# A change to a kernel

A Trainium2 kernel in raw Bass. Each change is traced through the code before it is run; then its result is given, and at the end why.

## The inputs

From the reference program:

~~~python
D_MODEL = 1024
BATCH = 1
SEQ = 256
DEPTH = 2
CTX_LEN = 256
GRID_W = 64
NORM_EPS = 1e-6
HY_WIDTH = 1024
HY_SHORT = 3
HY_EMB = 33
HY_BANDS = (HY_EMB - 1) // 2
HY_HIDDEN = 64
HY_TARGET = 1e-2
HY_SHORT_DECAY_PCT = 0.3
HY_LONG_DECAY_PCT = 1.5
ATT_HEADS = 8
ATT_KV_HEADS = 2
HEAD_DIM = 128
ATT_WIDTH = ATT_HEADS * HEAD_DIM
Q_BLOCK = 128
ROPE_THETA = 10000.0
EVEN_MIX = HY_WIDTH + ATT_WIDTH
EVEN_SPLITS = (3 * HY_WIDTH, HY_WIDTH, ATT_WIDTH, ATT_KV_HEADS * HEAD_DIM, ATT_KV_HEADS * HEAD_DIM, ATT_WIDTH)
EVEN_IN = sum(EVEN_SPLITS)
ML_HEADS = 8
ML_QK = 128
ML_V = 256
ML_WIDTH = ML_HEADS * ML_V
ML_CHUNK = 64
ML_SHORT = 3
ODD_SPLITS = (ML_HEADS * ML_QK, ML_HEADS * ML_QK, ML_WIDTH, ML_WIDTH, ML_WIDTH, 4 * ML_HEADS)
ODD_IN = sum(ODD_SPLITS)
N_EVEN = (DEPTH + 1) // 2
N_ODD = DEPTH // 2
MLA_HEADS = 8
MLA_Q_RANK = 256
MLA_KV_RANK = 128
MLA_NOPE = 64
MLA_ROPE = 32
MLA_V = 64
MOBA_HEADS = 8
MOBA_HEAD_DIM = 64
MOBA_BLOCK = 256
MOBA_TOPK = 3
RET_HEADS = 4
def setup_inputs(seed=0):
    out = dict(first_inputs(seed))
    for name, value in second_inputs(seed + 1).items():
        if name != "x":
            out[name + "_2"] = value
    return out
def setup_inputs(seed=0):
    import zlib
    import numpy as np
    out = dict(_drawn_inputs(seed))
    spreads = {}
    factors = {'g_post': 2.942,
     'e_conv_b': 4.243,
     'e_filt_freq': 6.403,
     'e_q_norm': 8.0,
     'e_k_norm': 8.0,
     'o_conv_b': 8.0,
     'o_head_norm': 3.843,
     'attn_norm_2': 3.288,
     'mla_q_norm_2': 8.0,
     'mla_kv_norm_2': 6.817,
     'ret_gn_w_2': 8.0,
     'ret_gn_b_2': 8.0,
     'final_norm_2': 7.47,
     'mlp_norm_2': 8.0}
    for name, (base, spread) in spreads.items():
        noise = np.random.default_rng([zlib.crc32(name.encode()), seed]).standard_normal(out[name].shape)
        drawn = base * np.exp(spread * noise) if base else spread * noise
        out[name] = jnp.asarray(drawn.astype(out[name].dtype))
    for name, factor in factors.items():
        out[name] = (out[name] * factor).astype(out[name].dtype)
    return out
~~~

## The kernel

This version passes the check below. Parts that the changes do not touch are left out, as marked.

~~~python
from contextlib import ExitStack, contextmanager
import math
import numpy as np
import concourse.bass as bass
from concourse import mybir
ALU = mybir.AluOpType
ACT = mybir.ActivationFunctionType
AX = mybir.AxisListType
F32 = mybir.dt.float32
F32R = mybir.dt.float32r
P = 128
D = 1024
KC = D // P
SEQ = 256
NT = 2 * SEQ // P
# ... lines 16 to 29 left out
BANK = 512
# ... lines 31 to 48 left out
class Chain:
    def __init__(self, sem):
        self.sem, self.n = sem, 0
# ... lines 52 to 55 left out
class Core:
    def __init__(self, nc, a, ctx):
# ... lines 58 to 62 left out
        self.cols = sb("cols", [P, NCOL])
        self.ident = sb("ident", [P, P])
# ... lines 65 to 69 left out
        self.ps = ctx.enter_context(nc.psum_tensor("psum", [P, 8, BANK], F32))
        keep = lambda name: ctx.enter_context(nc.semaphore(name))
# ... lines 72 to 78 left out
    def lasting(self, name):
        return self.ctx.enter_context(self.nc.semaphore(name))
# ... lines 81 to 88 left out
    def phase(self):
        old, self.old = self.old, self.fresh
        self.fresh = ([], ExitStack())
        with self.nc.Block() as block:
            if old[0]:
                @block.gpsimd
                def _(pool):
# ... lines 96 to 100 left out
        at = COL_AT[name] + i
        return self.cols[:, at:at + n]
class Split:
    def __init__(self, nc, c, name, shape):
        self.nc = nc
        self.lead = c.enter_context(nc.sbuf_tensor(name + "_lead", shape, F32R))
        self.rest = c.enter_context(nc.sbuf_tensor(name + "_rest", shape, F32R))
# ... lines 108 to 113 left out
class Joined(Split):
    def __init__(self, nc, c, name, shape):
        self.nc = nc
        self.pair = c.enter_context(nc.sbuf_tensor(name + "_pair", [shape[0], 2] + shape[1:], F32R))
        self.lead, self.rest = self.pair[:, 0], self.pair[:, 1]
# ... lines 119 to 127 left out
def weight_stream(a):
    halves, units, first = [], [], {}
# ... lines 130 to 137 left out
    def cols(name, w, starts, width=BANK, chunks=None):
# ... lines 139 to 148 left out
    def rows(name, w):
# ... lines 150 to 157 left out
    chunks = [(0, 4), (0, 5), (1, 0), (1, 1), (1, 2), (1, 3)]
# ... lines 159 to 174 left out
    for h, at in ((early, 0), (early, 1), (len(halves), 0), (len(halves), 1)):
# ... lines 176 to 205 left out
class Stream:
    RAW, BUF = 4, 4
    def __init__(self, core, keep):
        self.core = core
        self.halves, self.units, self.first = weight_stream(core.a)
# ... lines 211 to 217 left out
        for u, (h, _, _, _, _) in enumerate(self.units):
# ... lines 219 to 221 left out
        self.steps, self.before, self.signalled, self.held = {}, [0], 0, {}
# ... lines 223 to 242 left out
    def raw(self, u):
        h, at, k, n, _ = self.units[u]
        return self.slot(h)[:, at:at + k * n]
    def at(self, u):
        _, _, k, n, _ = self.units[u]
# ... lines 248 to 260 left out
    def parts(self, pe, u):
        pe.wait_ge(self.rest_ready, self.split_no[u] + 1)
        _, _, k, _, _ = self.units[u]
# ... lines 264 to 268 left out
        at = next(steps, None)
# ... lines 270 to 274 left out
        at = next(now[2], None)
# ... lines 276 to 279 left out
def run_stages(core, stages):
    nc = core.nc
    with core.phase() as block:
        @block.tensor
        def _(pe):
            merge(pe, [p for s in stages for p in s.tensor])
        @block.vector
        def _(dve):
            merge(dve, [p for s in stages for p in s.vector])
        @block.scalar
        def _(act):
            merge(act, [p for s in stages for p in s.scalar])
        @block.gpsimd
        def _(pool):
            merge(pool, [p for s in stages for p in s.gpsimd])
        @block.sync
        def _(sp):
            merge(sp, [p for s in stages for p in s.sync])
class Feed(Stage):
    def __init__(self, core, denses, raws=(), prime=None, offsets=(0.02, 0.3, 0.5), late=None, floor=None, rests_later=(), leads_later=()):
        self.core, self.raws, self.prime, self.offsets, self.rests_later, self.leads_later = core, raws, prime, offsets, dict(rests_later), dict(leads_later)
        late = late or (len(core.stream.units), 0)
        self.uses = sorted((u, at + (late[1] if u >= late[0] else 0)) for d in denses for it in d.items for u, at in zip(it.units, it.at))
        for u0, least in floor or ():
            self.uses = [(u, max(at, least) if u >= u0 else at) for u, at in self.uses]
        self.vector, self.scalar, self.sync = (self.rests,), (self.leads,), (self.loads,)
# ... lines 306 to 310 left out
        for u, at in self.uses:
            yield w.split_no[u] + w.BUF - 1, at
    def leads(self, act):
        for i, at in self.ahead():
# ... lines 315 to 317 left out
        for i, at in self.ahead():
# ... lines 319 to 321 left out
        w, free = self.core.stream, []
        for i, at in self.ahead():
# ... lines 324 to 330 left out
        for h, at, sem, value in sorted(free, key=lambda z: z[0]):
# ... lines 332 to 335 left out
class Item:
    def __init__(self, units, at, groups, src, act=None, dve=None, k0=0, ready=None, ready_k=None, first=0, joined=False, hold=2, sooner=0.0):
        self.units, self.at, self.groups, self.src, self.act, self.dve, self.k0, self.ready = units, at, groups, src, act, dve, k0, ready
        self.ready_k, self.first, self.joined, self.hold, self.sooner = ready_k, first, joined, hold, sooner
# ... lines 340 to 347 left out
class Dense(Stage):
    def __init__(self, core, tag, items, banks, free=None, outs_ready=None, prior=None):
        self.core, self.items, self.banks, self.free, self.outs_ready, self.prior = core, items, banks, free, outs_ready, prior
# ... lines 351 to 353 left out
        for it in items:
# ... lines 355 to 360 left out
            for g in range(G):
                self.last_step.append((it.units[-1], g - G + 1 - (it.hold - 1) * (g < it.first)))
                by_act, by_dve = bool(it.act and it.act(g)), bool(it.dve and it.dve(g))
# ... lines 364 to 434 left out
        for n, it, g, src, at in self.outs():
# ... lines 436 to 441 left out
    def dve_outs(self, dve):
        for n, it, g, src, at in self.outs():
            if self.way[n][1]:
                yield at + (0.25 if self.way[n][0] else 0)
                if self.dves[n] == 1 and self.outs_ready:
                    self.outs_ready(dve)
                dve.wait_ge(self.core.stream.chunk, self.product_at(n))
                if self.way[n][0]:
# ... lines 450 to 457 stand in the diff
        self.x_ready, self.squares = s("x_ready") if added else None, s("squares")
        self.meaned, self.rooted = (None, None) if squared else (s("meaned"), s("rooted"))
        self.rec_ready, self.turned, self.lead_out, self.ready = s("rec_ready"), s("turned"), s("lead_out"), s("h_ready")
        self.tensor, self.vector, self.scalar = (self.turn,), (self.adds, self.stats, self.rests), (self.roots, self.leads)
    def wait_ready(self, pe, q):
# ... lines 463 to 465 left out
    def place(self, k):
        if self.second is None:
            return self.t0 + 0.5 + 0.1 * k
        return self.t0 - 0.55 + 0.01 * k if k < 4 else self.second + 0.01 * k
    def adds(self, dve):
        if self.added:
            for n in range(2 * LT):
                yield self.t0 if self.second is None else self.t0 + (-1.0, -0.9, -0.3, -0.02)[n]
                add_bank(self.core, dve, self.added, n, self.x_ready)
    def stats(self, dve):
        core, nc, st = self.core, self.core.nc, self.scratch
        yield self.t0 + 2.0
        if self.added:
            dve.wait_ge(self.x_ready, 4)
        elif self.x_in:
            self.x_in(dve)
        core.dve_chain(dve, nc.vector.tensor_tensor_reduce(st["sq"][:, 1, :], core.x[:, 1, :], core.x[:, 1, :], 1.0 / D, EPS,
                                                           ALU.mult, ALU.add, st["mean"][:, 1:2]))
        dve.wait_ge(self.squares, 1)
        last = nc.vector.tensor_scalar(st["mean"][:, 0:1], st["ssq"], 1.0 / D, EPS, ALU.mult, ALU.add)
        if self.squared:
# ... lines 487 to 493 left out
    def roots(self, act):
        nc, st = self.core.nc, self.scratch
        yield self.t0 + 1.9
        if self.added:
            act.wait_ge(self.x_ready, 4)
        elif self.x_in:
            self.x_in(act)
        nc.scalar.activation(st["sq"][:, 0, :], self.core.x[:, 0, :], ACT.Square, accum_out=st["ssq"]).then_inc(self.squares, 1)
        if self.squared:
            return
        yield self.t0 + 2.9
        act.wait_ge(self.meaned, 1)
        nc.scalar.activation(st["root"], st["mean"], ACT.Sqrt).then_inc(self.rooted, 1)
    def turn(self, pe):
# ... lines 508 to 513 stand in the diff
                self.x_in(pe, k)
            if self.free:
                self.free(pe, k)
            for t in range(LT):
                at = k % 2 * SEQ + t * P
                mm = nc.tensor.transpose(ps[:, self.banks[k // 2], at:at + P], x[:, t, k * P:(k + 1) * P], self.core.ident[:])
# ... lines 520 to 522 left out
    def leads(self, act):
        nc = self.core.nc
        for k in range(KC):
            yield self.place(k) + 0.1
            act.wait_ge(self.turned, k - k % 2 + 2)
            nc.scalar.activation(self.into.lead[:, k, 0:SEQ], self.half(k), ACT.Identity,
                                 scale=self.gain(k)).then_inc(self.lead_out, 1)
    def rests(self, dve):
        nc = self.core.nc
        for k in range(KC):
            yield self.place(k) + (0.15 if self.second is None or k < 2 else 0.6 if k < 4 else 0.2)
            dve.wait_ge(self.lead_out, k - k % 2 + 2)
            nc.vector.scalar_tensor_tensor(out=self.into.rest[:, k, 0:SEQ], in0=self.half(k),
                                           scalar=self.gain(k), in1=self.into.lead[:, k, 0:SEQ].bitcast(F32),
                                           op0=ALU.mult, op1=ALU.subtract).then_inc(self.ready, 1)
def add_bank(core, dve, added, n, x_ready):
    nc, (banks, product_at, times) = core.nc, added
# ... lines 540 to 542 left out
    if times is None:
        nc.vector.tensor_tensor(xs, xs, core.ps[:, banks[n], :], ALU.add).then_inc(x_ready, 1)
    else:
        nc.vector.scalar_tensor_tensor(out=xs, in0=core.ps[:, banks[n], :], scalar=times[:, t:t + 1], in1=xs,
                                       op0=ALU.mult, op1=ALU.add).then_inc(x_ready, 1)
class Turn(Stage):
    def __init__(self, core, tag, blocks, times, banks, act=None, dve=None, ready=None, free=None, lags=(0.3, 0.6)):
        self.core, self.blocks, self.times, self.banks, self.act, self.dve, self.lags = core, blocks, times, banks, act, dve, lags
        self.ready, self.free = ready, free
        by_act, by_dve = [bool(act and act(n)) for n in range(len(blocks))], [bool(dve and dve(n)) for n in range(len(blocks))]
        self.turned = core.sem(tag + "turned")
        self.act_out = core.sem(tag + "act_out") if any(by_act) else None
        self.dve_out = core.sem(tag + "dve_out") if any(by_dve) else None
        self.way = list(zip(by_act, by_dve))
        self.acts = [sum(by_act[:n + 1]) for n in range(len(blocks))]
        self.dves = [sum(by_dve[:n + 1]) for n in range(len(blocks))]
        self.tensor, self.vector, self.scalar = (self.turns,), (self.dve_outs,), (self.act_outs,)
# ... lines 560 to 569 left out
    def bank(self, n, w):
# ... lines 571 to 573 left out
        nc, ps = self.core.nc, self.core.ps
# ... lines 575 to 586 left out
    def act_outs(self, act):
        for n, ins in enumerate(self.blocks):
            if self.way[n][0]:
                yield self.times[n] + self.lags[0]
                act.wait_ge(self.turned, n + 1)
                self.act(n)(act, self.bank(n, len(ins) * ins[0].shape[0])).then_inc(self.act_out, 1)
    def dve_outs(self, dve):
        for n, ins in enumerate(self.blocks):
            if self.way[n][1]:
# ... lines 596 to 599 left out
                self.dve(n)(dve, self.bank(n, len(ins) * ins[0].shape[0])).then_inc(self.dve_out, 1)
def row_bcast(a, name):
    at, n = ROW_AT[name]
    return a["rows"][at:at + n].partition_broadcast(P)
class FirstRoom:
    def __init__(self, core):
# ... lines 606 to 621 left out
class Filter(Stage):
    STEP = math.pi / (2 * SEQ)
    def __init__(self, core, room, banks, layers_at, taps_at, times, sums_at, last_at):
        self.core, self.room, self.banks, self.layers_at, self.taps_at, self.times, self.sums_at, self.last_at = core, room, banks, layers_at, taps_at, times, sums_at, last_at
# ... lines 626 to 646 left out
    def fetch(self, eng):
# ... lines 648 to 651 left out
        for i in range(2):
            rows = dft[i * SEQ:(i + 1) * SEQ, :].rearrange("(p e) n -> p (e n)", e=2).rearrange("p (q n) -> p q n", q=4)
            eng.dma_start(self.room.tabs[:, 2 * i:2 * i + 2].rearrange("p e h n -> p (e h) n"), rows[:, :, 0:P]).then_inc(self.dft_in, 16)
# ... lines 655 to 657 left out
        nc, ps = self.core.nc, self.core.ps
# ... lines 659 to 672 left out
    def bank(self, way, n):
# ... lines 674 to 685 left out
        core, nc, hd, link = self.core, self.core.nc, self.hd, self.core.dve_chain
# ... lines 687 to 756 left out
    def spectra(self, pe):
        for n, j, f in self.pieces():
# ... lines 759 to 765 left out
            for i in range(2):
                mm = self.core.nc.tensor.matmul(self.bank(1, n), self.room.tabs[:, 2 * i + e, h, :], self.filt[:, 2 * i + e, j * BANK:(j + 1) * BANK], start=(i == 0), stop=(i == 1))
# ... lines 768 to 779 left out
    def outs(self, dve):
        for n, j, f in self.pieces():
            yield self.times[n] + 1.2
            dve.wait_ge(self.F_done, n + 1)
            self.core.nc.vector.tensor_copy(self.room.F[:, f, j * BANK:(j + 1) * BANK], self.bank(1, n)).then_inc(self.F_out, 1)
# ... lines 785 to 788 left out
    def ends(self, dve):
        nc, F, link = self.core.nc, self.room.F, self.core.dve_chain
        for i, (dst, even, odd, op) in enumerate(((4, 0, 1, ALU.subtract), (0, 0, 1, ALU.add), (1, 2, 3, ALU.subtract), (2, 2, 3, ALU.add))):
            yield self.last_at + 0.4 * i
            if i == 0:
                dve.wait_ge(self.F_out, 8)
# ... lines 795 to 802 stand in the diff
        self.turn_at = turn_at or [at[2 * i + 1] + lags[1] for i in range(len(chunks))]
        self.copy_at = copy_at or [at[2 * i + 1] + lags[0] for i in range(len(chunks))]
        self.take_at = take_at or [z + lags[2] - lags[1] for z in self.turn_at]
        for u in units:
            core.stream.uses(u, 1)
        s = lambda n: core.sem(tag + n)
        self.rows_out, self.spread, self.summed = s("rows_out"), s("spread"), s("summed")
        self.mod_ready = s("mod_ready") if any(j < 4 for _, j in chunks) else None
        self.columns = core.small[:, 216:248]
        self.gate_i = max([i for i, z in enumerate(chunks) if z[1] == 5], default=len(chunks))
        self.gate_layer = chunks[self.gate_i][0] if self.gate_i < len(chunks) else None
        self.tensor, self.vector, self.scalar = (self.sums, self.turns), (self.dve_copies, self.takes), (self.copies,)
    def sums(self, pe):
        nc, ps, w, cond = self.core.nc, self.core.ps, self.core.stream, self.room.cond
        B = len(self.banks)
        for n, u in enumerate(self.units):
            i, r = n // 2, n % 2
            yield self.at[n]
            if n == 0:
# ... lines 822 to 827 stand in the diff
                mm = nc.tensor.matmul(ps[32 * c:32 * c + 32, self.banks[i % B], :], cond[:, 4 * r + c, :], z[:, c, :], start=(r == 0), stop=(r == 1))
            w.mark(mm, w.done_at(u))
    def copies(self, act):
        w = self.core.stream
        for i in range(len(self.chunks)):
            if i not in self.by_dve:
                yield self.copy_at[i]
                act.wait_ge(w.chunk, w.done_at(self.units[2 * i + 1]))
                if i >= len(self.rows):
                    act.wait_ge(self.spread, i - len(self.rows) + 1)
                self.core.nc.scalar.activation(self.rows[i % len(self.rows)], self.core.ps[:, self.banks[i % len(self.banks)], :], ACT.Copy).then_inc(self.rows_out, 1)
    def dve_copies(self, dve):
        w = self.core.stream
        for i in self.by_dve:
            yield self.copy_at[i]
            dve.wait_ge(w.chunk, w.done_at(self.units[2 * i + 1]))
            if i >= len(self.rows):
                dve.wait_ge(self.spread, i - len(self.rows) + 1)
            self.core.nc.vector.tensor_copy(self.rows[i % len(self.rows)], self.core.ps[:, self.banks[i % len(self.banks)], :]).then_inc(self.rows_out, 1)
# ... lines 847 to 850 left out
    def rows_at(self):
        return self.turn_at[self.gate_i] + 0.7
    def turns(self, pe):
        nc, ps, bank = self.core.nc, self.core.ps, self.spread_bank[0]
        for i, (l, j) in enumerate(self.chunks):
# ... lines 856 to 864 left out
            if i == self.gate_i:
# ... lines 866 to 868 left out
                nc.tensor.transpose(ps[0:KC * n, bank, 0:P], self.core.gate[:, 32 + KC * g:32 + KC * (g + n)], self.core.ident[:]).then_inc(self.spread, 1)
    def takes(self, dve):
        core, nc, ps, link = self.core, self.core.nc, self.core.ps, self.core.dve_chain
        for i, (l, j) in enumerate(self.chunks):
# ... lines 873 to 877 left out
            if i == self.gate_i:
# ... lines 879 to 881 left out
                nc.vector.tensor_copy(self.gate_out, ps[0:KC * (2 - l), self.spread_bank[0], 0:P]).then_inc(self.summed, 1)
# ... lines 883 to 892 left out
    def gate_columns(self, dve, l):
        core, nc = self.core, self.core.nc
        dve.wait_ge(self.summed, self.gate_i + 1)
        sums = core.gate[:, 56:72].rearrange("p (k s) -> p k s", s=2)
        bias, gain = core.gate[:, KC * l:KC * l + KC], core.gate[:, KC * (2 + l):KC * (3 + l)]
# ... lines 898 to 902 left out
class GateConstants(Stage):
    def __init__(self, core, rows, bank, at, loaded, free):
        self.core, self.rows, self.bank, self.at, self.loaded, self.free = core, rows, bank, at, loaded, free
        self.turned = core.sem("gc_turned")
        self.tensor, self.vector = (self.turns,), (self.outs,)
    def turns(self, pe):
# ... lines 909 to 911 left out
        self.core.nc.tensor.transpose(self.core.ps[:, self.bank, 0:4 * KC], self.rows, self.core.ident[0:4 * KC, 0:4 * KC]).then_inc(self.turned, 1)
# ... lines 913 to 916 left out
class Enter(Stage):
    def __init__(self, core, room, filt, mods):
        self.core, self.room, self.filt, self.mods = core, room, filt, mods
        self.turn_at = [-11.1, -10.8, -9.2, -8.9, -2.8, -2.5, -0.9, -0.6]
        self.idle = [(-24.5, 7), (-23.2, 10)]
        s = lambda n: core.sem("in_" + n)
        self.consts, self.x_in, self.cond_ready = s("consts"), (s("x"), s("ctx")), s("cond")
        self.squares, self.meaned, self.rooted, self.scaled = s("squares"), s("meaned"), s("rooted"), s("scaled")
        self.turned, self.h_out, self.ready = s("turned"), s("h_out"), s("h_ready")
        st = core.small
        self.ssq, self.mean, self.root, self.rec = (st[:, 4 * i:4 * i + 4] for i in range(4))
# ... lines 928 to 931 left out
    def load(self, sp):
        core, a = self.core, self.core.a
# ... lines 934 to 938 left out
        for i, (name, at) in enumerate((("x", 0), ("ctx", LT))):
            sp.dma_start(core.x[:, at:at + LT, :], a[name][0].rearrange("(t p) d -> p t d", p=P)).then_inc(self.x_in[i], 16)
    def begin(self, act):
        core, a = self.core, self.core.a
        yield -60
        act.dma_start(core.cols[:], a["cols"]).then_inc(self.consts, 16)
        act.dma_start(core.ident[:], a["ident"]).then_inc(self.consts, 16)
        act.wait_ge(self.consts, 32)
    def busy(self, pe):
        for at, n in self.idle:
# ... lines 949 to 957 left out
    def conds(self, act):
# ... lines 959 to 964 left out
    def stats(self, act):
        core, nc = self.core, self.core.nc
        for t in range(NT):
            yield -16.0 + 0.05 * t
            act.wait_ge(self.x_in[t // LT], 16)
# ... lines 970 to 974 left out
    def norms(self, dve):
        core, nc = self.core, self.core.nc
        yield -14.95
        dve.wait_ge(self.squares, 1)
        nc.vector.tensor_scalar(self.mean, self.ssq, 1.0 / D, EPS, ALU.mult, ALU.add).then_inc(self.meaned, 1)
# ... lines 980 to 984 left out
    def turns(self, pe):
        nc, ps, x = self.core.nc, self.core.ps, self.core.x
        for k in range(KC):
# ... lines 988 to 990 left out
            if k >= 2:
                pe.wait_ge(self.h_out, 2 * k - 2)
# ... lines 993 to 995 left out
    def leads(self, act):
        nc, ps, mod = self.core.nc, self.core.ps, self.core.mod
        for k in range(KC):
# ... lines 999 to 1004 left out
            for s in range(2):
                nc.scalar.activation(self.h32[:, k % 2, s * SEQ:(s + 1) * SEQ], ps[:, 6 + k % 2, s * SEQ:(s + 1) * SEQ], ACT.Identity,
                                     scale=mod[:, 0, 1, k, s:s + 1], bias=mod[:, 0, 0, k, s:s + 1]).then_inc(self.h_out, 1)
    def rests(self, dve):
        core, h = self.core, self.room.h
        for k in range(KC):
            yield self.turn_at[k] + 0.3
            dve.wait_ge(self.h_out, 2 * k + 2)
# ... lines 1013 to 1016 left out
class Rotary(Stage):
    def __init__(self, core, room, dense, kv_done, q_done, at):
        self.core, self.room, self.dense, self.kv_done, self.q_done, self.at = core, room, dense, kv_done, q_done, at
        s = lambda n: core.sem("ro_" + n)
        self.tabs_in, self.folded, self.squared, self.summed = core.lasting("rope_in"), s("folded"), s("squared"), s("summed")
        self.meaned, self.rooted, self.ready, self.scales = s("meaned"), s("rooted"), s("ready"), s("scales")
        st = core.small
        self.ssq, self.root, self.rec = (st[:, 16 + 40 * i:56 + 40 * i] for i in range(3))
        self.qs, self.nqs = st[:, 136:168], st[:, 168:200]
        self.gcol = st[:, 200:202]
        self.base, self.gains = room.F[:, 4, 0:512].rearrange("p (t n) -> p t n", t=LT), room.F[:, 4, 512:768]
        self.fold = [room.qs[:, 2048 + 512 * i:2560 + 512 * i].rearrange("p (t n) -> p t n", t=LT) for i in range(2)]
        self.vector, self.scalar, self.gpsimd = (self.folds, self.sums, self.spins), (self.squares, self.roots), (self.fetch,)
        self.done = 0
# ... lines 1031 to 1090 left out
        core, nc, r, link = self.core, self.core.nc, self.room, self.core.dve_chain
# ... lines 1092 to 1120 left out
class Attention(Stage):
    def __init__(self, core, tag, room, rotary, banks, start, step, out_of):
        self.core, self.room, self.rotary, self.banks, self.start, self.step, self.out_of = core, room, rotary, banks, start, step, out_of
        self.jobs = [(n, t) for n in range(HEADS) for t in range(NT)]
        s = lambda n: core.sem(tag + n)
        self.scored, self.negmax, self.exped, self.prob_ready = s("scored"), s("negmax"), s("exped"), s("prob_ready")
        self.turned, self.probT_ready, self.valued, self.out_done = s("turned"), s("probT_ready"), s("valued"), s("out_done")
        self.prob = room.xs[:, 0:1536].rearrange("p (i n) -> p i n", i=3)
        self.probT = room.xs[:, 1536:2560].rearrange("p (i n) -> p i n", i=2)
        st = core.small
        self.top, self.ntop, self.tot = (st[:, 16 + 32 * i:48 + 32 * i] for i in range(3))
        self.tensor = (self.scores, self.turns, self.values)
        self.vector, self.scalar = (self.maxima, self.norms, self.outs), (self.exps, self.copies)
# ... lines 1134 to 1143 left out
        for j, at in self.times(0):
# ... lines 1145 to 1152 left out
        nc, ps = self.core.nc, self.core.ps
        for j, at in self.times(0.4):
# ... lines 1155 to 1160 left out
        nc, ps = self.core.nc, self.core.ps
        for j, at in self.times(0.8):
# ... lines 1163 to 1171 left out
        for j, at in self.times(1.3):
# ... lines 1173 to 1178 left out
        nc, ps = self.core.nc, self.core.ps
        for j, at in self.times(1.8):
# ... lines 1181 to 1188 left out
        nc, ps = self.core.nc, self.core.ps
        for j, at in self.times(2.1):
# ... lines 1191 to 1197 left out
        nc, ps = self.core.nc, self.core.ps
        for j, at in self.times(2.7):
# ... lines 1200 to 1210 left out
        for j, at in self.times(3.1):
# ... lines 1212 to 1218 left out
    S = dst.shape[1] // SEQ
    d, u = (z.rearrange("p (s t) -> p s t", s=S) for z in (dst, src))
    core.dve_chain(dve, nc.vector.scalar_tensor_tensor(out=d[:, :, 1:], in0=u[:, :, :SEQ - 1], scalar=w0,
                                                       in1=d[:, :, 1:], op0=ALU.mult, op1=ALU.add))
    return nc.vector.scalar_tensor_tensor(out=d[:, :, :SEQ - 1], in0=u[:, :, 1:], scalar=w2,
                                          in1=d[:, :, :SEQ - 1], op0=ALU.mult, op1=ALU.add)
class LongConv(Stage):
    def __init__(self, core, room, att, dense, gT, x0T, X, gtok, Y, T2, snorm, banks, start, step):
        self.core, self.room, self.att, self.dense, self.gT, self.x0T, self.X = core, room, att, dense, gT, x0T, X
        self.gtok, self.Y, self.T2, self.snorm, self.banks, self.start, self.step = gtok, Y, T2, snorm, banks, start, step
        s = lambda n: core.sem("lc_" + n)
        self.turned, self.tok_ready, self.tabs_turned, self.tabs_ready = s("turned"), s("tok_ready"), s("tabs_turned"), s("tabs_ready")
        self.spect, self.copied, self.read, self.made, self.folded = s("spect"), s("copied"), s("read"), s("made"), s("folded")
        self.back, self.scaled, self.mixed = s("back"), s("scaled"), s("mixed")
        self.rounds = [(s, j) for s in range(2) for j in range(2)]
        self.tensor, self.vector, self.scalar = (
            (self.tables, self.turns, self.spectra, self.inverse), (self.sums, self.products, self.folds, self.mixes), (self.tables_back, self.tokens, self.copies, self.scales))
# ... lines 1236 to 1253 left out
        nc, ps = self.core.nc, self.core.ps
        for n, s, t, q, at in self.halves(0):
# ... lines 1256 to 1268 left out
        for n, s, t, q, at in self.halves(0.3):
# ... lines 1270 to 1275 left out
        nc, ps = self.core.nc, self.core.ps
# ... lines 1277 to 1309 left out
    def products(self, dve):
        nc, X, T2 = self.core.nc, self.X, self.T2
        Y = [self.Y[:, i, :] for i in range(4)]
# ... lines 1313 to 1335 left out
    def folds(self, dve):
        Y = self.Y
# ... lines 1338 to 1344 left out
        nc, ps = self.core.nc, self.core.ps
# ... lines 1346 to 1371 left out
        core, nc, link = self.core, self.core.nc, self.core.dve_chain
# ... lines 1373 to 1381 left out
class Rolling:
    def __init__(self, split):
        self.split = split
    def parts(self, at):
        return self.split.parts((at[0], at[1] % KC, at[2]))
class SourceSplit(Stage):
    def __init__(self, core, tag, source, split, units, at, ahead, free):
        self.core, self.source, self.split, self.units, self.at, self.ahead, self.free = core, source, split, units, at, ahead, free
        self.lead_out, self.ready = core.sem(tag + "lead_out"), core.sem(tag + "ready")
        self.scalar, self.vector = (self.leads,), (self.rests,)
# ... lines 1392 to 1406 left out
class Residual(Stage):
    def __init__(self, core, tag, dense, tiles, gate_of, st, junk, tmp, places, x_in=None, by_pool=(), parts=1):
        self.core, self.dense, self.tiles, self.gate_of, self.junk, self.tmp, self.places, self.x_in = core, dense, tiles, gate_of, junk, tmp, places, x_in
        self.by_pool, self.parts = by_pool, parts
        self.ssq, self.mean, self.root, self.rec = (st[:, tiles * i:tiles * (i + 1)] for i in range(4))
        s = lambda n: core.sem(tag + n)
        self.squared, self.meaned, self.rooted, self.read, self.x_ready = s("squared"), s("meaned"), s("rooted"), s("read"), s("x_ready")
        self.vector, self.scalar, self.gpsimd = (self.means, self.products, self.adds), (self.squares, self.roots), (self.pool_adds,)
    def bank(self, t):
# ... lines 1416 to 1473 left out
class OddNorm(Stage):
    def __init__(self, core, residual, h, xn, h32, st, places, turn_at):
        self.core, self.residual, self.h, self.xn, self.h32, self.places, self.turn_at = core, residual, h, xn, h32, places, turn_at
        self.ssq, self.mean, self.root, self.rec = (st[:, 4 * i:4 * i + 4] for i in range(4))
        s = lambda n: core.sem("on_" + n)
        self.squared, self.meaned, self.rooted, self.scaled = s("squared"), s("meaned"), s("rooted"), s("scaled")
        self.turned, self.h_out, self.ready = s("turned"), s("h_out"), s("ready")
        self.tensor, self.vector, self.scalar = (self.turns,), (self.means, self.norms, self.rests), (self.stats, self.roots, self.context_norms, self.leads)
# ... lines 1482 to 1492 left out
    def means(self, dve):
        for t in range(NT):
            yield self.places[t][1] - (0.05 if t < LT else 0.53)
            dve.wait_ge(self.squared, t + 1)
            self.core.nc.vector.tensor_scalar(self.mean[:, t:t + 1], self.ssq[:, t:t + 1], 1.0 / D, EPS, ALU.mult, ALU.add).then_inc(self.meaned, 1)
# ... lines 1498 to 1517 left out
    def turns(self, pe):
        nc, ps = self.core.nc, self.core.ps
        for n, s, k, at in self.blocks(0):
            yield at
            if k == 0:
                pe.wait_ge(self.scaled, 2 * s + 2)
                pe.wait_ge(self.residual.read, 2)
            if n >= 2:
                pe.wait_ge(self.h_out, n - 1)
# ... lines 1527 to 1529 left out
    def leads(self, act):
        nc, ps, mod = self.core.nc, self.core.ps, self.core.mod
        for n, s, k, at in self.blocks(0.1):
# ... lines 1533 to 1536 left out
            nc.scalar.activation(self.h32[:, n % 4, :], ps[:, 2 * (k % 2), 0:SEQ], ACT.Identity,
                                 scale=mod[:, 1, 1, k, s:s + 1], bias=mod[:, 1, 0, k, s:s + 1]).then_inc(self.h_out, 1)
    def rests(self, dve):
        for n, s, k, at in self.blocks(0.2):
            yield at
            dve.wait_ge(self.h_out, n + 1)
# ... lines 1543 to 1549 left out
def even_layer(core, room):
# ... lines 1551 to 1557 left out
    mods0 = Mods(core, "m0_", r, [(0, 0), (0, 2), (0, 1), (0, 3)], range(u, u + 8), [-20.6, -18.1, -15.6, -15.0, -10.5, -9.9, -7.0, -6.4],
                 (r.qs[:, 4608:5120],), (4,), (5,), lambda pe: enter.wait_rows(pe), lambda pe: None, lags=(0.65, 2.0, 2.3), by_dve=(0, 1), turn_at=(-14.3, -13.2, -7.3, -4.4),
                 copy_at=(-17.45, -14.98, -9.25, -5.75), take_at=(-15.0, -14.7, -7.0, -4.1))
# ... lines 1561 to 1591 left out
    def second_free(pe):
        pe.wait_ge(mods0.rows_out, 4)
        pe.wait_ge(enter.h_out, 2 * KC)
# ... lines 1595 to 1600 left out
    def fetch_gates(pool):
        yield -4.0
        pool.dma_start(gate_consts.rows, a["rows"][0:4 * KC * P].rearrange("(r p) -> r p", p=P)).then_inc(gates_in, 16)
# ... lines 1604 to 1617 left out
    def take_head(n):
        h, gain = order[n], rotary.gcol[:, n < 2:(n < 2) + 1]
# ... lines 1620 to 1622 left out
        def by_dve(dve, src):
# ... lines 1624 to 1662 left out
    X = [z[:, i * BANK:(i + 1) * BANK] for z in (r.F[:, 3, :], r.qk[:, 4096:5120]) for i in range(2)]
# ... lines 1664 to 1681 left out
    x_in = core.sem("x_in_again")
    def reload(act):
        yield 65.1
        act.wait_ge(conv.mixed, 16)
        act.dma_start(core.x[:, 0:LT, :], a["x"][0].rearrange("(t p) d -> p t d", p=P)).then_inc(x_in, 16)
        act.dma_start(core.x[:, LT:NT, :], a["ctx"][0].rearrange("(t p) d -> p t d", p=P)).then_inc(x_in, 16)
    D = 64.0
    where = span(range(u, u + 16), D, 2.0)
# ... lines 1690 to 1700 left out
    source = SourceSplit(core, "eo_", lambda b: core.hT[:, b, :] if b < KC else x0T[:, b - KC, :], r.h, where["units"], where["at"], 4.0, source_free)
    dense = Dense(core, "e_out_", [Item(**where, groups=[("tokens", t, j * BANK, (j + 1) * BANK) for t in range(NT) for j in range(2)],
                                        src=Rolling(r.h), ready=source.wait_ready, first=4, hold=3)], range(8), prior=banks_free)
    odd = OddRoom(core)
    st = core.small
# ... lines 1706 to 1712 stand in the diff
        yield D + 2.0
        act.wait_ge(conds, 1)
        for s, name in enumerate(("c", "c_ctx")):
            nc.scalar.activation(r.cond[:, :, s], col(name, 0, KC), ACT.Silu).then_inc(conds, 1)
    def fetch_gate(pool):
        yield D
        pool.wait_ge(conv.mixed, 16)
        nc.gpsimd.memset(r.cond[:], 0.0).then_inc(conds, 1)
        yield D + 39.9
# ... lines 1722 to 1725 left out
    def gates_there(dve):
        yield D + 28.55
        dve.wait_ge(gates_in, 16 * 4)
    norm = OddNorm(core, res, odd.h, r.hs.rearrange("p (t d) -> p t d", t=NT), r.qs[:, 4096:5120].rearrange("p (i n) -> p i n", i=4),
                   st[:, 16:32], [tuple(D + z for z in row) for row in ((29.6, 29.8, 29.9), (29.9, 30.2, 30.3), (35.5, 37.1, 37.35, 37.4), (36.35, 37.12, 37.37, 37.42))], ((D + 32.5, 0.15), (D + 38.9, 0.27)))
    qk = odd_queries(core, odd, norm, D + 33.2, lambda pe, n: pe.wait_ge(res.read, 3 + n // 2))
    run_stages(core, [dense1, att, conv, dense, source, res, norm, mods2, qk, Feed(core, (dense1, dense, qk), (mods2,), floor=((where["units"][-2], D + 31.6), (where["units"][-1], D + 33.0)), rests_later=[(stream.split_no[first["o_q2"] + 2], 1.2), (stream.split_no[first["o_q2"] + 3], 0.2), (stream.split_no[first["o_k"]], 1.0)], leads_later=[(stream.split_no[first["o_k"]], 1.0)]),
                      Program(scalar=(reload, cond_again), vector=(gates_there,), gpsimd=(fetch_gate,))])
    return odd
class HeadFeatures:
    def __init__(self, split, first):
        self.split, self.first = split, first
# ... lines 1738 to 1745 left out
class OddRoom:
    def __init__(self, core):
# ... lines 1748 to 1777 left out
def odd_queries(core, odd, norm, at, prior):
# ... lines 1779 to 1786 left out
    for names, chan0, dst, width, dt in (("o_q", "o_q2"), 0, odd.qT, SEQ, 1.06), (("o_k", "o_k2"), 8, odd.kT, 2 * SEQ, 2.0):
        act_out, dve_out = out_of(dst, chan0)
        s = 0 if width == SEQ else 1
        for i in range(2):
            u = first[names[i]]
            items.append(Item(**span(range(u, u + 4), at, dt), groups=[("features", m, 0, width) for m in range(4)], src=odd.h,
                              act=lambda g, i=i, f=act_out: f(4 * i + g), dve=lambda g, i=i, f=dve_out: f(4 * i + g),
                              ready_k=(lambda pe, k, s=s: norm.wait_ready(pe, s, k)) if i == 0 else None, first=2 if width == SEQ else 0, sooner=0.2 if width == SEQ else 0.0))
            at += 4 * dt
    return Dense(core, "o_qk_", items, (4, 5, 6, 7), prior=prior)
class MlstmGates(Stage):
    def __init__(self, core, odd, at, banks):
        self.core, self.odd, self.at, self.banks = core, odd, at, banks
        s = lambda n: core.sem("mg_" + n)
        self.fetched, self.zeroed, self.split = core.lasting("gate_tables_in"), s("zeroed"), s("split")
        self.products, self.logged, self.abs_ready, self.cum_ready = s("products"), s("logged"), s("abs_ready"), s("cum_ready")
        self.turned, self.done = s("turned"), s("done")
        self.tot = core.small[0:40, 80:82]
        self.tensor, self.vector, self.scalar, self.gpsimd = (self.sums, self.turn), (self.splits, self.chain), (self.leads, self.logs), (self.fetch,)
# ... lines 1806 to 1836 left out
    def chain(self, dve):
        core, nc, ps, g, link = self.core, self.core.nc, self.core.ps, self.odd.scratch, self.core.dve_chain
        I, FG, LF, T, CUM, ONE = range(6)
# ... lines 1840 to 1886 left out
class Mlstm(Stage):
    def __init__(self, core, odd, gates, dense, taps_done, banks, starts, step):
        self.core, self.odd, self.gates, self.dense, self.taps_done, self.banks, self.starts, self.step = core, odd, gates, dense, taps_done, banks, starts, step
        s = lambda n: core.sem("ml_" + n)
        self.spread_in = [core.lasting(f"spread_in{i}") for i in range(2)]
        self.negmax, self.decayed, self.floored, self.scored = s("negmax"), s("decayed"), s("floored"), s("scored")
        self.mixed, self.turned, self.WT_ready, self.valued, self.out_done, self.squared = s("mixed"), s("turned"), s("WT_ready"), s("valued"), s("out_done"), s("squared")
        self.tensor = (self.scores, self.turns, self.values)
        self.vector, self.scalar, self.gpsimd = (self.maxima, self.mixes, self.outs), (self.decays, self.copies, self.squares), (self.spreads,)
# ... lines 1896 to 2012 left out
class HeadNorm(Stage):
    def __init__(self, core, odd, heads, dense, starts):
        self.core, self.odd, self.heads, self.dense, self.starts = core, odd, heads, dense, starts
        s = lambda n: core.sem("hn_" + n)
        self.gain_in, self.gained, self.meaned, self.rooted, self.scaled = core.lasting("head_gain_in"), s("gained"), s("meaned"), s("rooted"), s("scaled")
        self.vector, self.scalar, self.gpsimd = (self.gains, self.means, self.scales), (self.roots,), (self.fetch,)
# ... lines 2019 to 2061 left out
def odd_layer(core, odd):
# ... lines 2063 to 2068 left out
        def free(eng):
            if i >= 2 and g < 2:
                eng.wait_ge(heads.valued, 4 * (i - 1))
# ... lines 2072 to 2098 left out
    norm = HeadNorm(core, odd, heads, dense, [at + 8.6 for at in starts])
# ... lines 2100 to 2116 left out
    res = Residual(core, "or_", out, LT, [2, 2], core.small[:, 64:72], core.hT[:, 0:2, :].rearrange("p k t -> p (k t)"),
# ... lines 2118 to 2125 left out
class OddEnd:
    def __init__(self, stages, denses, heads, residual, at):
        self.stages, self.denses, self.heads, self.residual, self.at = stages, denses, heads, residual, at
# ... lines 2129 to 2132 left out
    def x_ready(self, eng, k=KC - 1):
# ... lines 2134 to 2154 left out
class CausalAttention(Stage):
    def __init__(self, core, tag, heads, scale, mask, prob, probT, stat, oT, block0, banks, start, step, ready, free):
        self.core, self.heads, self.scale, self.mask, self.prob, self.probT, self.oT, self.block0 = core, heads, scale, mask, prob, probT, oT, block0
        self.banks, self.start, self.step, self.ready, self.free = banks, start, step, ready, free
        self.top, self.ntop, self.tot, self.rec = stat
        s = lambda n: core.sem(tag + n)
        self.scored, self.negmax, self.exped, self.prob_ready, self.turned = s("scored"), s("negmax"), s("exped"), s("prob_ready"), s("turned")
        self.probT_ready, self.valued, self.lead_out, self.out_done = s("probT_ready"), s("valued"), s("lead_out"), s("out_done")
        self.tensor = (self.scores, self.turns, self.values)
        self.vector, self.scalar = (self.maxima, self.norms, self.rests), (self.exps, self.copies, self.leads)
# ... lines 2165 to 2171 left out
    def scores(self, pe):
        nc, ps = self.core.nc, self.core.ps
        for j, at in self.pairs(0):
# ... lines 2175 to 2180 left out
            for t, (lo, hi) in enumerate(((0, P), (P, 3 * P))):
                for i in range(2):
                    q, k, _ = self.heads[2 * j + i]
# ... lines 2184 to 2263 left out
class Retention(Stage):
    def __init__(self, core, tag, rT, rv, decay, sc, out, banks, start, step, ready, free, decay_ready):
        self.decay_ready = decay_ready
        self.core, self.rT, self.rv, self.decay, self.sc, self.out = core, rT, rv, decay, sc, out
        self.banks, self.start, self.step, self.ready, self.free = banks, start, step, ready, free
        s = lambda n: core.sem(tag + n)
        self.scored, self.decayed, self.valued, self.out_done = s("scored"), s("decayed"), s("valued"), s("out_done")
        self.tensor, self.vector = (self.scores, self.values), (self.decays, self.outs)
# ... lines 2272 to 2321 left out
class Program(Stage):
    def __init__(self, tensor=(), vector=(), scalar=(), gpsimd=(), sync=()):
        self.tensor, self.vector, self.scalar, self.gpsimd, self.sync = tensor, vector, scalar, gpsimd, sync
class Part:
    def __init__(self, lead, rest):
        self.lead, self.rest = lead, rest
    def parts(self, at):
        return self.lead[at], self.rest[at]
class Room:
    def __init__(self, core, c):
# ... lines 2332 to 2376 left out
def second_block(core, out, odd_end):
    with ExitStack() as c:
        room = Room(core, c)
        added = None
        for l in range(DEPTH):
            added = second_layer(core, room, out, l, added, None if l else odd_end)
def second_layer(core, room, result, l, added, odd_end):
    nc, a, ps, first, col = core.nc, core.a, core.ps, core.stream.first, core.col
    T = f"b{l}_"
# ... lines 2386 to 2396 left out
        return dict(units=list(range(u, u + n)), at=[at + dt * i for i in range(n + 1)])
    t0 = odd_end.at + 3.8 if odd_end else 0.0
    def norm_free(pe, k):
        if k == 0:
            odd_end.turn_free(pe)
# ... lines 2402 to 2408 stand in the diff
                          ready=norm1.wait_ready if i == 0 else None))
        u, at = u + 4, at + 4.0
    items.append(Item(**span(u, 4, at, 0.85), groups=toks(IN2_FIRST), src=r.h, **shared(lambda t: r.lr[:, t, :])))
    u, at = u + 4, at + 3.4
# ... lines 2413 to 2421 left out
    def fetch(pool):
        yield t0 - 8.0
        if l == 0:
            odd_end.tables_free(pool)
# ... lines 2426 to 2448 left out
    moba_turn = Turn(core, T + "bt_", blocks, [t0 + z for z in (7.0, 7.4, 11.0, 11.4)], (3, 4),
                     free=lambda pe: pe.wait_ge(odd_end.residual.read, 2 * LT) if odd_end else None,
# ... lines 2451 to 2603 left out
    def gn_affine(pool):
# ... lines 2605 to 2610 left out
        step = lambda t, z, op: nc.gpsimd.tensor_tensor(ret_out[:, t, :], ret_out[:, t, :], z, op)
# ... lines 2612 to 2682 left out
    norm2 = Turned(core, T + "n2_", at, lambda k: col(f"mn{l}", k), r.h, r.norm, r.rec2, (2, 7, 3, 4), ((0, 1, 5, 6), wo.product_at, None),
                   squared=True, second=at + 0.5)
    at += 0.05
    items = []
    squared, up_ready = core.sem(T + "squared"), core.sem(T + "up_ready")
# ... lines 2688 to 2731 left out
class Finish(Stage):
    def __init__(self, core, room, product_at, banks, times, out, at):
        self.core, self.room, self.product_at, self.banks, self.by, self.result, self.at = core, room, product_at, banks, times, out, at
        s = lambda n: core.sem("f_" + n)
        self.x_ready, self.squared, self.meaned, self.rooted, self.gained, self.ready = s("x_ready"), s("squared"), s("meaned"), s("rooted"), s("gained"), s("ready")
        st = core.small
        self.ssq, self.part, self.mean, self.root, self.rec = st[:, 24:28], st[:, 28:30], st[:, 30:32], st[:, 32:34], st[:, 34:36]
        self.rec_ready, self.first_ready = s("rec_ready"), s("first_ready")
        self.vector, self.scalar, self.sync = (self.adds, self.means, self.gains, self.recs, self.scales), (self.squares, self.roots, self.first_scale, self.third_store), (self.stores,)
# ... lines 2741 to 2934 left out
~~~

## The check

Each version is built for the chip and then run in the instruction-level simulator with its race detector on. The run must end, and the outputs must be finite and agree with the reference within bounds. A version can fail by a data race, a semaphore race, a deadlock, NaN or inf, wrong values, a read of memory that it has not written, or a refusal by the build. The simulator fills memory that was never written with NaN and refuses most reads of bytes that still belong to an earlier tile.

## Change 1, to the kernel above

~~~diff
--- before.py
+++ after.py
@@ -450,8 +450,8 @@
                     dve.wait_ge(self.act_read, self.acts[n])
                 it.dve(g)(dve, src).then_inc(self.dve_read, 1)
 class Turned(Stage):
-    def __init__(self, core, tag, at, gain, into, scratch, rec, banks, added=None, squared=False, x_in=None, free=None, second=None):
-        self.second = second
+    def __init__(self, core, tag, at, gain, into, scratch, rec, banks, added=None, squared=False, x_in=None, free=None, second=None, busy=0):
+        self.second, self.busy = second, busy
         self.squared, self.x_in, self.free = squared, x_in, free
         self.core, self.t0, self.gain, self.into, self.scratch, self.rec, self.banks, self.added = core, at, gain, into, scratch, rec, banks, added
         s = lambda n: core.sem(tag + n)
@@ -508,6 +508,10 @@
         nc, ps, x = self.core.nc, self.core.ps, self.core.x
         for k in range(KC):
             yield self.place(k)
+            if self.busy and k == 0:
+                if self.free:
+                    self.free(pe, k)
+                keep_busy(self.core, self.banks[0], self.busy)
             if self.added and k % 4 == 0:
                 pe.wait_ge(self.x_ready, k // 2 + 2)
             elif self.x_in and k % 4 == 0:
@@ -795,8 +799,12 @@
             last = nc.vector.tensor_tensor(F[:, dst, :], F[:, even, :], F[:, odd, :], op)
             if i < 3:
                 link(dve, last)
+def keep_busy(core, bank, n):
+    for _ in range(n):
+        core.nc.tensor.matmul(core.ps[:, bank, SEQ:2 * SEQ], core.ident[:], core.cols[:, 0:SEQ], start=True, stop=True)
 class Mods(Stage):
-    def __init__(self, core, tag, room, chunks, units, at, rows, banks, spread_bank, ready, free, lags=(0.3, 0.65, 1.0), by_dve=(), turn_at=None, copy_at=None, take_at=None):
+    def __init__(self, core, tag, room, chunks, units, at, rows, banks, spread_bank, ready, free, lags=(0.3, 0.65, 1.0), by_dve=(), turn_at=None, copy_at=None, take_at=None, busy=None):
+        self.busy = busy or {}
         self.core, self.room, self.chunks, self.units, self.at = core, room, chunks, units, at
         self.rows, self.banks, self.spread_bank, self.ready, self.free = rows, banks, spread_bank, ready, free
         self.lags, self.by_dve = lags, by_dve
@@ -822,6 +830,8 @@
                 self.ready(pe)
             if r == 0 and i >= B:
                 pe.wait_ge(self.rows_out, i - B + 1)
+            if n in self.busy:
+                self.busy[n](pe)
             w.wait_landed(pe, w.units[u][0])
             z = w.raw(u).rearrange("p (k n) -> p k n", k=4)
             for c in range(4):
@@ -1706,7 +1716,7 @@
     res = Residual(core, "er_", dense, NT, [0, 0, 1, 1], st[:, 0:16], r.qk[:, 2048:3072], (r.qk[:, 3072:4096], r.qk[:, 4096:5120]),
                    [tuple(D + z for z in row) for row in ((28.6, 28.7, 28.9, 29.1), (28.8, 29.0, 29.3, 29.4), (31.5, 31.8, 32.0, 35.3), (32.62, 32.78, 32.8, 35.6))], x_in=lambda eng: eng.wait_ge(x_in, 32))
     mods2 = Mods(core, "m2_", r, [(1, 4), (1, 5)], range(first["mod1g"], first["mod1g"] + 4), [D + z for z in (32.1, 32.2, 32.7, 32.75)], (r.qs[:, 2560:3072], r.qs[:, 3072:3584]), (1, 3), (1,),
-                 lambda pe: (pe.wait_ge(conds, 3), pe.wait_ge(res.read, 2)), lambda pe: None, lags=(1.4, 5.9, 6.2), take_at=(D + 37.62, D + 37.9))
+                 lambda pe: (pe.wait_ge(conds, 3), pe.wait_ge(res.read, 2)), lambda pe: None, lags=(1.4, 5.9, 6.2), take_at=(D + 37.62, D + 37.9), busy={3: lambda pe: (pe.wait_ge(norm.h_out, 1), keep_busy(core, 0, 9))})
     mods2.gate_out = core.ga[0:KC, 2, P:2 * P]
     conds = core.sem("conds")
     def cond_again(act):
@@ -2402,7 +2412,7 @@
         if k in (2, 4, 6):
             decay_turn.wait_out(pe, (1, 2, 0)[k // 2 - 1])
     norm1 = Turned(core, T + "n1_", t0 - 2.5, lambda k: col(f"an{l}", k), r.h, r.norm, r.rec, (3, 4, 5, 6) if l else (5, 6, 7, 4), added,
-                   x_in=odd_end.x_ready if odd_end else None, free=norm_free if odd_end else None)
+                   x_in=odd_end.x_ready if odd_end else None, free=norm_free if odd_end else None, busy=4 if odd_end else 3)
     items, u, at = [], first[f"moba{l}"], t0
     for i, dst in enumerate((r.mqk[:, 0], r.mqk[:, 1], r.mv[:])):
         items.append(Item(**span(u, 4, at, 1.0), groups=toks(BANK), src=r.h, **shared(lambda t, d=dst: d[:, t, :]),
~~~

### Trace

1. The diff, hunk by hunk.
   - `Turned.__init__` gains `busy=0` and stores it.
   - `Turned.turn` gains, at k == 0, a call of `free` and then `keep_busy` on `banks[0]`.
   - A new `keep_busy` issues n matmuls into `ps[:, bank, SEQ:2 * SEQ]` from `ident` and `cols[:, 0:SEQ]`.
   - `Mods` gains a `busy` dictionary.
   - `Mods.sums` calls `self.busy[n](pe)` before `wait_landed`.
   - `mods2` passes key 3: wait for `norm.h_out` at 1, then 9 matmuls into bank 0.
   - `norm1` passes 4 with `odd_end` (bank 5) and 3 without (bank 3).
   No semaphore, tile or increment is added.

2. Operands of `keep_busy`. `self.ident = sb("ident", [P, P])` is the stationary operand, [128, 128]. The moving operand is `cols[:, 0:256]`, [128, 256]. The output is partitions 0 to 127, fp32 columns 256 to 511 of one bank, which is bytes 1024 to 2047: 1 KiB inside one 2 KiB bank. The Trainium skill's PSUM page limits a matmul to one bank and 512 columns, which 256 meets. Is `cols` at least 256 wide? NCOL and the column layout stand in omitted lines, so that cannot be settled from the printed code.

3. Are those SBUF bytes written first? `act.dma_start(core.cols[:], a["cols"])` and the same for `ident` fill both tiles whole, and `act.wait_ge(self.consts, 32)` holds the ACT queue until both land. This belongs to `Enter`. `mods2` runs in the later `run_stages` with `dense1, att, conv`, and its sums come after `lambda pe: (pe.wait_ge(conds, 3), pe.wait_ge(res.read, 2))`. `norm1` comes later again. Printed uses of `col(...)` are reads (gains, Silu inputs); no printed line writes `cols` after the load. The input is a finite table, so no NaN arises from unwritten memory.

4. Does anything read the dummy products? In `Turned`, `at = k % 2 * SEQ + t * P` puts k=0 at columns 0 and 128, and k=1 at 256 and 384. So k=1 overwrites 256 to 511 of `banks[0]`. `leads` waits `self.turned, k - k % 2 + 2`, which for k=0 is 2, so both k=0 and k=1 have finished. The dummies precede them on PE, and the skill's TensorE page says matmuls complete in program order. The stale products are gone before any read.

5. `mods2` order on PE. Its times are D+32.1, 32.2, 32.7, 32.75, so n = 3 is at 32.75. `OddNorm` has turn place `(D + 32.5, 0.15)`; if blocks step by 0.15, then n=0 is at 32.50 in bank 0, n=1 at 32.65 in bank 2, and n=2 at 32.80 in bank 0 again. Banks follow `ps[:, 2 * (k % 2), 0:SEQ]` in `leads`. The dummies therefore stand after transpose n=1 and before n=2.

6. Can the dummies hit ACT reading bank 0? Different columns would not help: the skill's PSUM page puts a collision at bank × quadrant. Block 0 is read by the activation ending `.then_inc(self.h_out, 1)`, one increment per block. `norm.h_out >= 1` means that read has completed. Block 2's read needs a transpose which PE issues after the dummies, and in-order completion puts them before its `turned` increment. The next read of `leads`, block 1, is in bank 2. `rests` waits on `h_out` and works behind the ACT copy in `h32`.

7. Could Residual still read bank 0? The `mods2` ready at n=0 waits `res.read` at 2, and `turns` does the same at k == 0. With 4 tiles over 8 banks, in tile order, the two reads release tiles 0 and 1, banks 0 to 3, which agrees with the banks 1, 3 of `mods2` and 0, 2 of `norm`.

8. Does the start flag disturb a sum in flight? At n=2 (i=1, r=0) `start` opens bank 3; at n=3 (r=1) it continues bank 3. The dummies clear bits only in bank 0. Bank 1 holds chunk 0, already complete. The accumulation is untouched, so no wrong value follows here.

9. Can the new wait hang? PE waits for h_out 1, produced by ACT from transpose 0, already issued at 32.50. In the old order, transpose n=2 at 32.80 waited `n - 1` = 1 on the same semaphore. Only the last two-unit step of `sums` sits clearly in between. ACT reaches block 0's copy at 32.6, before the tile 3 square at 32.62, so it does not need that later PE step. `norm` and `conds` are names bound before the lambda runs.

10. `norm1` with `odd_end`, bank 5. `norm_free(pe, 0)` calls `odd_end.turn_free(pe)`, now ahead of `x_in` as well as after it. The bodies printed are waits, so a repeat is harmless provided `turn_free` is only waits. The old order put `x_in` first, so did `x_in` alone guard bank 5? The body of `turn_free` is left out; its name and its place at k == 0 say that it frees the first transpose bank. The decay waits at k = 2, 4, 6 guard banks 6, 7, 4, not 5. No printed line gives another reader of bank 5.

11. `norm1` without `odd_end`, bank 3, `free` None. Previously `pe.wait_ge(self.x_ready, k // 2 + 2)`, value 2, preceded the first write; the three dummies now skip it. Is bank 3 among the `added` banks? That tuple is in left-out lines. `x_ready` at 2 covers only two adds, and banks 3, 4 both take transposes under that wait, with 5, 6 under 4. Bank 3 is likely outside the banks of the four adds of 2·LT. Layer 1 restarts at `t0 = 0.0`, which fits a new `run_stages` Block. Earlier readers of bank 3 belong to the former phase, and no printed access conflicts.

12. Forecast. The riskiest access printed is the bank 0 burst beside `OddNorm.leads`; `pe.wait_ge(norm.h_out, 1)` together with the issue place before block 2 closes it. What remains rests on unprinted lines: the reach of `turn_free`, the `added` banks of layer 1, and the width of `cols`. A bank conflict is the likeliest fault if one exists. The change is expected to pass.

Verdict before the run: it passes the check (chance of passing: 80 in 100).

### Result

The version passed the check. It also gave the right result on a Trainium2 chip.

## Why change 1 passed

A near version failed with a data race:

~~~text
PsumBankConflict: PSUM bank conflict (core 0): Activation READ(psum) and the earlier PE WRITE(psum) both use PSUM bank 0, partitions 0-31, and nothing orders them: the earlier instruction is PE instruction #2239 and engine Activation is only synchronized with PE instructions through #2227.
Prior Instruction I-3650 :  PE Matmult out=[dt.float32@psum_set+256:[[4096, 128], [1, 256]]] in=[dt.float32@cols_set:[[275, 128], [1, 256]], dt.float32@ident_set:[[128, 128], [1, 128]]] start_tensor_calc=True stop_tensor_calc=True tile_size=(128, 128) tile_position=(0, 0) 
[cut]
~~~

From that version to this one:

~~~diff
--- before.py
+++ after.py
@@ -832,5 +832,5 @@
                 pe.wait_ge(self.rows_out, i - B + 1)
             if n in self.busy:
-                keep_busy(self.core, *self.busy[n])
+                self.busy[n](pe)
             w.wait_landed(pe, w.units[u][0])
             z = w.raw(u).rearrange("p (k n) -> p k n", k=4)
@@ -1717,5 +1717,5 @@
                    [tuple(D + z for z in row) for row in ((28.6, 28.7, 28.9, 29.1), (28.8, 29.0, 29.3, 29.4), (31.5, 31.8, 32.0, 35.3), (32.62, 32.78, 32.8, 35.6))], x_in=lambda eng: eng.wait_ge(x_in, 32))
     mods2 = Mods(core, "m2_", r, [(1, 4), (1, 5)], range(first["mod1g"], first["mod1g"] + 4), [D + z for z in (32.1, 32.2, 32.7, 32.75)], (r.qs[:, 2560:3072], r.qs[:, 3072:3584]), (1, 3), (1,),
-                 lambda pe: (pe.wait_ge(conds, 3), pe.wait_ge(res.read, 2)), lambda pe: None, lags=(1.4, 5.9, 6.2), take_at=(D + 37.62, D + 37.9), busy={3: (0, 9)})
+                 lambda pe: (pe.wait_ge(conds, 3), pe.wait_ge(res.read, 2)), lambda pe: None, lags=(1.4, 5.9, 6.2), take_at=(D + 37.62, D + 37.9), busy={3: lambda pe: (pe.wait_ge(norm.h_out, 1), keep_busy(core, 0, 9))})
     mods2.gate_out = core.ga[0:KC, 2, P:2 * P]
     conds = core.sem("conds")
~~~

The easiest break is PSUM bank 0 in `mods2`. The nine matmuls of `keep_busy(core, 0, 9)` write columns 256 to 511 of that bank. ScalarE, in `OddNorm.leads`, copies a transposed block out of `ps[:, 2 * (k % 2), 0:SEQ]`, which is bank 0 for even k. The columns differ, but the Trainium skill's PSUM page says that two engines collide per bank and 32-partition quadrant.

The line that keeps it right is `pe.wait_ge(norm.h_out, 1)` in front of the burst. `h_out` rises once per completed copy, so value 1 means that block 0 has been read. The next read of bank 0 belongs to block 2, whose transpose PE issues later; ScalarE reaches it only through PE work that completes after the burst.

The near version had `busy={3: (0, 9)}` and called `keep_busy(self.core, *self.busy[n])` with no wait. Its message names a PE Matmult with output at `psum_set+256`, inputs `cols_set` and `ident_set`, and an Activation read of bank 0. Activation was synchronized with PE only through #2227, while the matmul was #2239. That read is likely block 0's copy, since the message does not print the reader. The two lines that differ put the wait between them. The rule comes from the message and the PSUM page.

The trace in hindsight. The forecast was right. Step 6 decided it: the wait on `h_out` and in-order PE completion close both neighbouring reads of bank 0. No step that decides the forecast is false, but two side remarks are. Step 10 says that no printed line gives another reader of bank 5, yet the `o_qk_` Dense drains banks `(4, 5, 6, 7)` in an earlier `run_stages`, and `norm2` later adds from banks `(0, 1, 5, 6)`. Step 9 speaks of a "two-unit step" of `sums`, but each n takes one unit, so only the unit of n = 3 stands there. Step 5's order assumes a step of 0.15 between blocks, because the body of `blocks` is left out. Step 7 takes the map from tiles to banks by agreement. Steps 10 and 11 guess at `turn_free` and at the `added` banks; the printed `((0, 1, 5, 6), wo.product_at, None)` belongs to `norm2`, so it does not confirm them. Step 2 left the width of `cols` open; the message's row of 275 settles that 256 columns fit. The pass settles for the simulator that neither early burst of `norm1` conflicts, and the chip run gave the right result.

To carry over. When filler matmuls are added to a PSUM bank that another engine drains, check that PE waits for the completed drain of that bank before the burst. Disjoint columns of the same bank and quadrant do not separate the two engines.
